# A change to a kernel

A Trainium2 kernel in raw Bass. Each change is traced through the code before it is run; then its result is given, and at the end why.

## The inputs

From the reference program:

~~~python
D_MODEL = 1024
BATCH = 1
SEQ = 512
DEPTH = 2
D_FF = 2816
LN_EPS = 1e-5
RMS_EPS = 1e-6
DEEPNORM_ALPHA = (2 * DEPTH) ** 0.25
DEEPNORM_BETA = (8 * DEPTH) ** -0.25
HALF_STEP = 0.5
N_EVEN = (DEPTH + 1) // 2
N_ODD = DEPTH // 2
NEG = -1e30
BIG = 1e9
ALIBI_MAX_BIAS = 8.0
MLA_HEADS = 8
MLA_Q_RANK = 384
MLA_KV_RANK = 256
MLA_NOPE = 64
MLA_ROPE = 32
MLA_V = 64
ROPE_THETA = 10000.0
MLA_BLOCK = 128
NSA_HEADS = 8
NSA_KV_GROUPS = 2
NSA_HEADS_PER_GROUP = NSA_HEADS // NSA_KV_GROUPS
NSA_HEAD_DIM = 64
CMP_LEN = 32
CMP_STRIDE = 16
CMP_HIDDEN = 256
SEL_BLOCK = 64
SEL_TOPK = 16
WIN = 512
NSA_CHUNK = SEL_BLOCK
DIL_PATTERNS = ((128, 1), (512, 4), (2048, 16))
DIL_GROUPS = 3
DIL_HEADS_PER_GROUP = 4
DIL_HEAD_DIM = 128
DIL_CHUNK = 128
DIL_MAX_WIN = 2048
NSA_KV_WIDTH = NSA_KV_GROUPS * NSA_HEAD_DIM
EVEN_SPLITS = (MLA_Q_RANK, MLA_KV_RANK, MLA_ROPE, NSA_HEADS * NSA_HEAD_DIM) + (NSA_KV_WIDTH,) * 6 + (3 * NSA_HEADS,)
EVEN_IN = sum(EVEN_SPLITS)
~~~

The reference program's inputs, by name, type and shape:

~~~text
x: float32 [1, 512, 1024]
positions: int32 [1, 512]
ln1_g: float32 [2, 1024]
ln1_b: float32 [2, 1024]
ffn1_w_gate: float32 [2, 1024, 2816]
ffn1_w_up: float32 [2, 1024, 2816]
ffn1_w_down: float32 [2, 2816, 1024]
mix_in_even: float32 [1, 1024, 1976]
mla_q_norm: float32 [1, 384]
mla_kv_norm: float32 [1, 256]
mla_w_uq: float32 [1, 384, 768]
mla_w_uk: float32 [1, 256, 512]
mla_w_uv: float32 [1, 256, 512]
nsa_cmp_pos: float32 [1, 32, 64]
nsa_cmp_k_w1: float32 [1, 2048, 256]
nsa_cmp_k_w2: float32 [1, 256, 64]
nsa_cmp_v_w1: float32 [1, 2048, 256]
nsa_cmp_v_w2: float32 [1, 256, 64]
mix_out_even: float32 [1, 1024, 1024]
mix_in_odd: float32 [1, 1024, 4608]
mix_out_odd: float32 [1, 512, 1024]
ln2_g: float32 [2, 1024]
ln2_b: float32 [2, 1024]
ffn2_w_gate: float32 [2, 1024, 2816]
ffn2_w_up: float32 [2, 1024, 2816]
ffn2_w_down: float32 [2, 2816, 1024]
ln3_g: float32 [2, 1024]
ln3_b: float32 [2, 1024]
~~~

## The kernel

This version passes the check below. Parts that the changes do not touch are left out, as marked.

~~~python
from contextlib import ExitStack
import numpy as np
import concourse.bass as bass
from concourse import mybir
F32 = mybir.dt.float32
F32R = mybir.dt.float32r
I32 = mybir.dt.int32
ACT = mybir.ActivationFunctionType
ALU = mybir.AluOpType
AX = mybir.AxisListType
P = 128
D_MODEL, SEQ, DEPTH, D_FF = 1024, 512, 2, 2816
KD = D_MODEL // P
KF = D_FF // P
TT = SEQ // P
ALPHA = (2 * DEPTH) ** 0.25
LN_EPS, RMS_EPS = 1e-5, 1e-6
BIG = 1e30
H = 8
Q_RANK, KV_RANK, NOPE, ROPE = 384, 256, 64, 32
KQ, KV = Q_RANK // P, KV_RANK // P
MLA_SCALE = (NOPE + ROPE) ** -0.5
DH = 64
NSA_SCALE = DH ** -0.5
NC = SEQ // 16 - 1
CMP_K = 16
NB = 2 * NC
DIL = ((128, 1), (512, 4), (2048, 16))
DG, DHEADS = 3, 4
DIL_SCALE = P ** -0.5
NSA_SLOPES = [2.0 ** (-8.0 * (n + 1) / H) for n in range(H)]
DIL_SLOPES = [2.0 ** (-8.0 * (n + 1) / (DG * DHEADS)) for n in range(DG * DHEADS)]
C_INVD, C_RMS_EPS, C_FREQ, C_TURN, C_PHASE, C_QN = range(6)
N_CST = C_QN + H // 2
MAGIC = 1.5 * 2.0 ** 23
# ... lines 36 to 38 left out
PI_SAFE = float(np.nextafter(np.float32(np.pi), np.float32(0)))
class Store:
    pass
RAW, SPLIT = 4, 2
UNIT = KD * P
LEAD = SPLIT
EVEN_IN_UNITS, EVEN_CMP_UNITS, UQ_UNITS = 19, 8, 4
EVEN_UNITS = EVEN_IN_UNITS + EVEN_CMP_UNITS + 2 + UQ_UNITS + KD
ODD_IN_UNITS = 3 * DG * DHEADS
ODD_OUT_UNITS = KD // 2 + 1
ODD_UNITS = ODD_IN_UNITS + ODD_OUT_UNITS
DN_BLOCKS = (8, 7, 7)
DN_STARTS = (0, 8, 15)
FFN_W = [KD * P] * (2 * KF) + [b * P for b in DN_BLOCKS] * KD
VG = 2 * 2 * DH + 24
VG_TILES = ((0, 3), (3, 6), (6, 8))
EVEN_W = ([KD * P] * 16 + [(b - a) * VG for a, b in VG_TILES] + [KD * P] * EVEN_CMP_UNITS + [KV * 512] * 2
          + [2 * KQ * P] * UQ_UNITS + [KD * P] * KD)
ODD_W = [KD * P] * ODD_IN_UNITS + [2 * (DHEADS - 1) * P] * (KD // 2) + [KD * P]
WIDTH = FFN_W + EVEN_W + FFN_W + FFN_W + ODD_W + FFN_W
U_FFN = [0, len(FFN_W) + EVEN_UNITS, 2 * len(FFN_W) + EVEN_UNITS,
         3 * len(FFN_W) + EVEN_UNITS + ODD_UNITS]
U_EVEN = len(FFN_W)
U_ODD = 3 * len(FFN_W) + EVEN_UNITS
N_UNITS = len(WIDTH)
LN_OF_FFN = (0, 2, 3, 5)
GU_STEPS = KF // 2
DN_STEPS = 2
DN_UNITS = 12
def load_unit(sp, t, u, src, width, d=0):
    sp.wait_ge(t.units_split, d + (u + 1))
    sp.dma_start(t.raw[:, u % RAW, :width], src).then_inc(t.raw_landed[u % RAW], 16)
def split_hi(act, t, u, d=0):
    if u >= N_UNITS:
        return
    act.wait_ge(t.raw_landed[u % RAW], d * (16 // RAW) + 16 * (u // RAW + 1))
    act.wait_ge(t.units_used, d + (u + 1))
    act.activation(t.whi[:, u % SPLIT, :WIDTH[u]], t.raw[:, u % RAW, :WIDTH[u]],
                   ACT.Copy).then_inc(t.units_hi, 1)
def split_lo(dve, t, u, d=0):
    if u >= N_UNITS:
        return
    dve.wait_ge(t.units_hi, d + (u + 1))
    dve.tensor_tensor(t.wlo[:, u % SPLIT, :WIDTH[u]], t.raw[:, u % RAW, :WIDTH[u]],
                      t.whi[:, u % SPLIT, :WIDTH[u]].bitcast(F32), ALU.subtract
                      ).then_inc(t.units_split, 1)
def split_ready(pe, t, u, d=0):
    pe.wait_ge(t.units_split, d + (RAW + u + 1))
def used(eng, t, u, d=0):
    eng.wait_ge(t.units_used, d + (SPLIT + u + 1))
def product3(pe, out, wh, wl, xh, xl, start, stop):
    pe.matmul(out, wl, xh, start=start, stop=False)
    pe.matmul(out, wh, xl, start=False, stop=False)
    return pe.matmul(out, wh, xh, start=False, stop=stop)
# ... lines 93 to 105 left out
def first_pair(pe, t, u0, banks, x_ready):
    split_ready(pe, t, u0 + 1)
    for k in range(KD):
        pe.wait_ge(x_ready, k + 1)
        b = slice(k * P, k * P + P)
        for j in range(2):
            s = (u0 + j) % SPLIT
            last = product3(pe, banks[j][:, :], t.whi[:, s, b], t.wlo[:, s, b],
                            t.xh[:, k, :], t.xl[:, k, :], k == 0, k == KD - 1)
            if k == KD - 1:
                last.then_inc(t.units_used, 1)
def ffn_tensor(pe, t, f, x_ready):
    u0, ln = U_FFN[f], LN_OF_FFN[f]
    pe.sem_inc(t.h_mul[f], 2)
    pe.sem_inc(t.z_done[ln], 2)
    def gate_up(j, i):
        split_ready(pe, t, u0 + j, 4 * i)
        if j % 2 == 0:
            pe.wait_ge(t.h_mul[f], 2 * i + (j // 2 + 1))
        for k in range(KD):
            b = slice(k * P, k * P + P)
            s = (u0 + j) % SPLIT
            last = product3(pe, t.bank[j][:, :], t.whi[:, s, b], t.wlo[:, s, b],
                            t.xh[:, k, :], t.xl[:, k, :], k == 0, k == KD - 1)
        last.then_inc(t.units_used, 1)
# ... lines 131 to 137 left out
    with pe.Fori(0, DN_STEPS) as i:
        for j in range(DN_UNITS):
            m, part = divmod(j, 3)
            split_ready(pe, t, u1 + j, DN_UNITS * i)
            if part == 0:
                pe.wait_ge(t.z_done[ln], 4 * i + (m + 1))
            for kk in range(DN_BLOCKS[part]):
                k = DN_STARTS[part] + kk
# ... lines 146 to 155 left out
    def silu(j, i):
        if j % 2 == 0:
            used(act, t, u0 + j, 4 * i)
            act.wait_ge(t.h_mul[f], 2 * i + (j // 2 + 1))
            act.activation(t.sg[:, j // 2, :], t.bank[j][:, :], ACT.Silu).then_inc(t.silu_done[f], 1)
# ... lines 161 to 172 left out
def ffn_vector(dve, t, f):
    u0, u1, ln = U_FFN[f], U_FFN[f] + 2 * KF, LN_OF_FFN[f]
# ... lines 175 to 188 left out
    def residual(j, i):
        m, part = divmod(j, 3)
        if part < 2:
            return
        used(dve, t, u1 + j, DN_UNITS * i)
        dst = bass.ds(4 * i + m, 1)
        dve.scalar_tensor_tensor(t.xt[:, dst, :], t.xt[:, dst, :], 2 * ALPHA,
                                 t.bank[4 + m % 2][:, :].rearrange("p (a n) -> p a n", a=1),
                                 ALU.mult, ALU.add).then_inc(t.z_done[ln], 1)
    with dve.Fori(0, GU_STEPS - 1) as i:
        for j in range(4):
            split_lo(dve, t, u0 + j + LEAD, 4 * i)
            hidden(j, i)
    for j in range(4):
        split_lo(dve, t, u1 - 4 + j + LEAD)
        hidden(j, GU_STEPS - 1)
    with dve.Fori(0, DN_STEPS - 1) as i:
        for j in range(DN_UNITS):
            split_lo(dve, t, u1 + j + LEAD, DN_UNITS * i)
            residual(j, i)
    for j in range(DN_UNITS):
        split_lo(dve, t, u2 - DN_UNITS + j + LEAD)
        residual(j, DN_STEPS - 1)
NORM_SLOTS = 4
KEEP_WARM_BANK = 2
SUMMED = KD - 1
def sums_gpsimd(g, t, ln):
    if ln:
        g.wait_ge(t.maps, 2 * (ln - 1) + 2)
        g.wait_ge(t.norm_b, KD * (ln - 1) + KD)
        g.wait_ge(t.norm_c, KD * (ln - 1) + KD)
    g.memset(t.zsum[:, :], 0.0).then_inc(t.acc[ln], 1)
    g.memset(t.qsum[:, :], 0.0).then_inc(t.acc[ln], 1)
    with g.Fori(0, SUMMED) as m:
        z = t.xt[:, bass.ds(m, 1), :]
        g.wait_ge(t.z_done[ln], m + 3)
        g.wait_ge(t.acc[ln], 3 * m + 2)
        g.tensor_tensor(t.sq3, z, z, ALU.mult).then_inc(t.acc[ln], 1)
        g.tensor_tensor(t.zsum3, t.zsum3, z, ALU.add).then_inc(t.acc[ln], 1)
        g.wait_ge(t.acc[ln], 3 * m + 3)
        g.tensor_tensor(t.qsum3, t.qsum3, t.sq3, ALU.add).then_inc(t.acc[ln], 1)
def keep_warm(pe, t, count):
    for _ in range(count):
        pe.matmul(t.bank[KEEP_WARM_BANK][:, 0:P], t.ones[:, :], t.ident[:, :], start=True, stop=True)
def norm_tensor(pe, t, ln):
    def by_token(bank, at, src):
        for i in range(TT):
            last = pe.matmul(bank[:, at + i:at + i + 1], src[:, i * P:i * P + P],
                             t.cst[:, C_INVD:C_INVD + 1], start=True, stop=True)
        last.then_inc(t.col_sums, 1)
    if ln == 0:
        pe.wait_ge(t.consts_in, t.n_consts)
    pe.wait_ge(t.acc[ln], 2 + 3 * SUMMED)
    by_token(t.bank[6], 0, t.zsum)
    by_token(t.bank[6], 4, t.qsum)
    pe.wait_ge(t.z_done[ln], KD + 2)
    by_token(t.bank[7], 0, t.xt[:, KD - 1, :])
    pe.wait_ge(t.last_sq, ln + 1)
    by_token(t.bank[7], 4, t.sq)
    for n, (b, src) in enumerate(((7, t.zsum), (6, t.sq))):
        if n == 0:
            keep_warm(pe, t, 10)
        pe.wait_ge(t.diag, TT * 2 * ln + TT * (n + 1))
        pe.matmul(t.bank[b][:, :], t.ones[:, :], src[:, :], start=True, stop=True).then_inc(t.maps, 1)
    if ln < 5:
        keep_warm(pe, t, 16)
def norm_scalar(act, t, ln):
    if ln == 0:
        act.wait_ge(t.consts_in, t.n_consts)
    act.wait_ge(t.acc[ln], 2 + 3 * SUMMED)
    act.wait_ge(t.z_done[ln], KD + 2)
    act.activation(t.sq[:, :], t.xt[:, KD - 1, :], ACT.Square).then_inc(t.last_sq, 1)
    act.wait_ge(t.col, 6 * ln + 4)
    act.activation(t.std[:, :], t.var[:, :], ACT.Sqrt).then_inc(t.std_done, 1)
    which, layer = ln % 3, ln // 3
    for k in range(KD):
        act.wait_ge(t.norm_b, KD * ln + k + 1)
        tmp = t.norm_tmp[k % NORM_SLOTS][:, :]
        gain, bias = (t.gains[:, 2 * which + n, layer, k:k + 1] for n in range(2))
        if ln < 5:
            act.activation(t.xh[:, k, :], tmp, ACT.Identity, bias=bias, scale=gain).then_inc(t.x_hi[ln], 1)
        act.activation(t.xt[:, k, :], tmp, ACT.Identity, bias=bias, scale=gain).then_inc(t.norm_c, 1)
def norm_vector(dve, t, ln):
    eps = LN_EPS * (1 if ln % 3 == 1 else 4)
    c = t.col
    dve.wait_ge(t.col_sums, 4 * ln + 2)
    dve.tensor_copy(t.part_stats[:, :], t.bank[6][:, 0:8]).then_inc(c, 1)
    dve.wait_ge(t.col_sums, 4 * ln + 4)
    dve.wait_ge(c, 6 * ln + 1)
    dve.tensor_tensor(t.stats[:, :], t.part_stats[:, :], t.bank[7][:, 0:8], ALU.add).then_inc(c, 1)
    dve.wait_ge(c, 6 * ln + 2)
    dve.tensor_tensor(t.mu2[:, :], t.stats[:, 0:4], t.stats[:, 0:4], ALU.mult).then_inc(c, 1)
    dve.wait_ge(c, 6 * ln + 3)
    dve.scalar_tensor_tensor(t.var[:, :], t.stats[:, 4:8], eps, t.mu2[:, :], ALU.add,
                             ALU.subtract).then_inc(c, 1)
    dve.wait_ge(t.std_done, ln + 1)
    dve.reciprocal(t.rstd[:, :], t.std[:, :]).then_inc(c, 1)
    dve.wait_ge(c, 6 * ln + 5)
    for i in range(TT):
        dve.tensor_scalar(t.zsum[:, i * P:i * P + P], t.ident[:, :], t.rstd[:, i:i + 1], None,
                          ALU.mult).then_inc(t.diag, 1)
    dve.scalar_tensor_tensor(t.nmr[:, :], t.stats[:, 0:4], -1.0, t.rstd[:, :], ALU.mult,
                             ALU.mult).then_inc(c, 1)
    dve.wait_ge(c, 6 * ln + 6)
    for i in range(TT):
        dve.tensor_scalar(t.sq[:, i * P:i * P + P], t.ident[:, :], t.nmr[:, i:i + 1], None,
                          ALU.mult).then_inc(t.diag, 1)
    for k in range(KD + 1):
        if k < KD:
            dve.wait_ge(t.maps, 2 * ln + 1)
            dve.tensor_tensor(t.xt[:, k, :], t.xt[:, k, :], t.bank[7][:, :], ALU.mult).then_inc(t.norm_a, 1)
        if k >= 1:
            n = k - 1
            dve.wait_ge(t.maps, 2 * ln + 2)
            dve.wait_ge(t.norm_a, KD * ln + n + 1)
            if n >= NORM_SLOTS:
                dve.wait_ge(t.norm_c, KD * ln + n - NORM_SLOTS + 1)
            dve.tensor_tensor(t.norm_tmp[n % NORM_SLOTS][:, :], t.xt[:, n, :], t.bank[6][:, :],
                              ALU.add).then_inc(t.norm_b, 1)
def norm_gpsimd(g, t, ln):
    for k in range(KD):
        g.wait_ge(t.norm_c, KD * ln + k + 1)
        g.tensor_tensor(t.xl[:, k, :], t.xt[:, k, :], t.xh[:, k, :].bitcast(F32),
                        ALU.subtract).then_inc(t.x_ready[ln], 1)
def mixer_residual(dve, t, ln, m):
    dve.scalar_tensor_tensor(t.xt[:, m, :], t.xt[:, m, :], ALPHA, t.bank[4 + m % 2][:, :],
                             ALU.mult, ALU.add).then_inc(t.z_done[ln], 1)
T_BANKS = 2
PT_SLOTS = 4
# ... lines 318 to 342 left out
        item.first, item.last, item.fill_end = it["first"], it["last"], it["fill_end"]
# ... lines 344 to 346 left out
def scores_tensor(pe, a, it):
    for f in it.fills:
        if f >= len(a.score):
            pe.wait_ge(a.scores_read, f - len(a.score) + 1)
        runs = [r for r in it.runs if r[0] == f]
        for _, bc, _, w, q, k, _, _ in runs:
            last = pe.matmul(a.score[f % len(a.score)][:, bc:bc + w], q, k, start=True, stop=True)
        last.then_inc(a.scores_ready, 1)
def turn_tensor(pe, a, it, c):
    chunk, _, blocks = it.chunks[c]
    pe.wait_ge(a.probs_ready, it.n + 1)
    if chunk >= T_BANKS:
        pe.wait_ge(a.pt_ready, chunk - T_BANKS + 1)
    for j, (col, w, _) in enumerate(blocks):
        last = pe.transpose(a.turn[chunk % T_BANKS][0:w, j * P:j * P + P],
                            a.s[:, it.n % a.slots, col:col + w], a.ident[:, :])
    last.then_inc(a.turned, 1)
def values_tensor(pe, a, it, c):
    chunk, b0, blocks = it.chunks[c]
    pe.wait_ge(a.pt_ready, chunk + 1)
    ofill, row, rows, slot = it.place
    if it.opens and c == 0 and ofill >= len(a.obank):
        pe.wait_ge(a.o_ready, ofill - len(a.obank) + 1)
    for j, (_, w, v) in enumerate(blocks):
        last = pe.matmul(a.obank[ofill % len(a.obank)][row:row + rows, slot * P:slot * P + P], v,
                         a.pt[0:w, chunk % PT_SLOTS, j * P:j * P + P],
                         start=it.first and b0 + j == 0, stop=it.last and b0 + j == it.n_blocks - 1)
    last.then_inc(a.values_done, 1)
def softmax_max(dve, a, it):
# ... lines 376 to 385 left out
    dve.tensor_reduce(a.nmax[:, it.n % a.slots:it.n % a.slots + 1], a.s[:, it.n % a.slots, 0:it.width],
                      AX.X, ALU.max, negate=True).then_inc(a.max_ready, 1)
def softmax_scale(dve, a, it):
    c = slice(it.n % a.slots, it.n % a.slots + 1)
    dve.wait_ge(a.exp_done, it.n + 1)
    dve.reciprocal(a.inv[:, c], a.den[:, c]).then_inc(a.inv_ready, 1)
def output_lo(dve, a, it):
    f = it.fill_end
    if f is not None:
        dve.wait_ge(a.o_hi, f + 1)
        dve.tensor_tensor(a.ol[:, a.ktile[f], :], a.obank[f % len(a.obank)][:, :],
                          a.oh[:, a.ktile[f], :].bitcast(F32), ALU.subtract).then_inc(a.o_ready, 1)
def exponent(act, a, it):
    c = slice(it.n % a.slots, it.n % a.slots + 1)
    act.wait_ge(a.max_ready, it.n + 1)
    if it.n >= a.slots:
        act.wait_ge(a.inv_ready, it.n - a.slots + 1)
    s = a.s[:, it.n % a.slots, 0:it.width]
    act.activation(s, s, ACT.Exp, bias=a.nmax[:, c], accum_out=a.den[:, c]).then_inc(a.exp_done, 1)
def copy_out(act, a, it):
    for chunk, _, blocks in it.chunks:
        w, cols = blocks[0][1], len(blocks) * P
        act.wait_ge(a.turned, chunk + 1)
        if chunk >= PT_SLOTS:
            act.wait_ge(a.values_done, chunk - PT_SLOTS + 1)
        act.activation(a.pt[0:w, chunk % PT_SLOTS, 0:cols], a.turn[chunk % T_BANKS][0:w, 0:cols],
                       ACT.Copy).then_inc(a.pt_ready, 1)
def output_hi(act, a, it):
    f = it.fill_end
    if f is not None:
        act.wait_ge(a.values_done, it.chunks[-1][0] + 1)
        act.activation(a.oh[:, a.ktile[f], :], a.obank[f % len(a.obank)][:, :], ACT.Copy).then_inc(a.o_hi, 1)
def attention_gpsimd(g, a, items):
    for it in items:
        c = slice(it.n % a.slots, it.n % a.slots + 1)
        s = a.s[:, it.n % a.slots, 0:it.width]
        g.wait_ge(a.inv_ready, it.n + 1)
        g.tensor_scalar(s, s, a.inv[:, c], 1.0, ALU.mult, ALU.mult).then_inc(a.probs_ready, 1)
KPE, XCMP, KSW, QN, VSW, HCMP, UK, HT, UV, KC, VC, UQ = 5, 6, 10, 12, 16, 20, 22, 26, 28, 32, 33, 34
HID = 2 * P
RMS_AFTER = 8
def emptied(n):
    by_scalar = (0 if n < HCMP else 2 if n < HT else 4) + (min(n - UV + 1, TT) // 2 if n >= UV else 0)
    return n + 1 - by_scalar
def shared(n):
    if n < HT:
        return n - UK + 1
    return TT + (n - UV + 1) // 2 if n < KC else TT + TT // 2 + n - UQ + 1
# ... lines 434 to 454 left out
def even_tensor(pe, t, x_ready):
    e = t.even
    def tile(n):
        before = n - 4
        if HCMP <= before < UK:
            pe.wait_ge(e.gelu, before - HCMP + 1)
        elif HT <= before < UV:
            pe.wait_ge(e.gelu, before - HT + 3)
        elif before >= 0:
            pe.wait_ge(e.evac, emptied(before))
            if before >= UK and before not in (KC, VC):
                pe.wait_ge(e.half_out, shared(before))
        return t.bank[n % 4]
    def unit(u):
        split_ready(pe, t, U_EVEN + u)
        s = (U_EVEN + u) % SPLIT
        return t.whi[:, s, :], t.wlo[:, s, :]
# ... lines 472 to 495 left out
    for kind in range(2):
        bank = tile(HCMP + kind)
# ... lines 498 to 507 left out
        bank = tile(UK + m)
# ... lines 509 to 514 left out
    for kind in range(2):
        bank = tile(HT + kind)
# ... lines 517 to 523 left out
        bank = tile(UV + i)
# ... lines 525 to 529 left out
    bank = tile(KC)
    pe.wait_ge(e.gelu, 4)
    for m in range(2):
        last = pe.matmul(bank[:, 0:NB], t.w2k[:, m, :], e.gel[:, 0, m, :], start=m == 0, stop=m == 1)
    last.then_inc(e.tile_done, 1)
    bank = tile(VC)
# ... lines 536 to 557 left out
    for m in range(KD):
        wh, wl = unit(33 + m)
        pe.wait_ge(t.z_done[1], m + 1)
        pe.wait_ge(e.o_ready, KD)
        for k in range(KD):
# ... lines 563 to 566 left out
def even_vector(dve, t):
    e = t.even
    def rope(bank, tab, out):
        dve.tensor_tensor(e.ra[64:96, :], bank[64:96, :], tab[64:96, :], ALU.mult).then_inc(e.rope, 1)
        dve.tensor_tensor(e.rb[64:96, :], bank[96:128, :], tab[96:128, :], ALU.mult).then_inc(e.rope, 1)
        dve.wait_ge(e.rope, 2)
        return dve.tensor_tensor(out, e.ra[64:96, :], e.rb[64:96, :], ALU.add)
    for u in range(EVEN_UNITS - KD):
# ... lines 575 to 619 left out
        elif u == 27:
            dve.wait_ge(e.gate_exp, 1)
            dve.tensor_scalar(e.gate[:, :], e.gate[:, :], 1.0, None, ALU.add).then_inc(e.gate_step, 1)
            dve.wait_ge(e.gate_step, 1)
            dve.reciprocal(e.gate[:, :], e.gate[:, :]).then_inc(e.gate_step, 1)
# ... lines 625 to 672 left out
def even_scalar(act, t):
    e = t.even
    for u in range(EVEN_UNITS - KD):
        if u < 27:
            split_hi(act, t, U_EVEN + u + LEAD)
        if 1 <= u <= KV + KQ:
            x = u - 1
            act.wait_ge(e.evac, x + 1)
            if x >= 3:
                act.wait_ge(e.rms_sum, x - 2)
            act.activation(t.lnbuf[x % 3][:, :], e.craw[:, x, :], ACT.Square).then_inc(e.squared, 1)
        if u == RMS_AFTER:
            for r in range(2):
                act.wait_ge(e.rms_sum, (KV, KV + KQ)[r])
                act.activation(e.rs[:, r, :], t.bank[4 + r][:, :], ACT.Sqrt,
                               bias=t.cst[:, C_RMS_EPS:C_RMS_EPS + 1]).then_inc(e.rms_std, 1)
        if u == RMS_AFTER + 5:
            for x in range(KV + KQ):
# ... lines 691 to 696 left out
        if 19 <= u < 25:
# ... lines 698 to 700 left out
            src = e.qn[:, x, :] if x < 4 else e.kn[:, x - 4, :]
            act.activation(t.xh[:, x, :], src, ACT.Copy).then_inc(e.n_hi, 1)
        if u in (22, 26):
            kind = (u - 22) // 4
# ... lines 705 to 760 left out
def even_gpsimd(g, t):
    e = t.even
    for kind in range(2):
# ... lines 764 to 772 left out
    for x in range(6):
        g.wait_ge(e.n_hi, x + 1)
        src = e.qn[:, x, :] if x < 4 else e.kn[:, x - 4, :]
        g.tensor_tensor(t.xl[:, x, :], src, t.xh[:, x, :].bitcast(F32), ALU.subtract).then_inc(e.n_lo, 1)
    g.wait_ge(e.n_lo, 6)
    for h in range(H):
        c = slice(*((64, 96), (96, 128))[h % 2])
        g.wait_ge(e.evac, emptied(UQ + h))
        if h:
            g.wait_ge(e.q_rot, h)
        g.tensor_tensor(e.qt[64:96, h, :], e.ra[c, :], e.rb[c, :], ALU.add).then_inc(e.q_rot, 1)
    g.wait_ge(e.q_rot, H)
    even_attention_gpsimd(g, t)
EARLY = 3
S_LEAD = 4
V_LAG = 2
TURN_LAG = 5
COPY_LAG, HI_LAG = 3, 8
SUM_LAG, LO_LAG = 6, 9
S_SLOTS, COLS, ACC_SLOTS = 5, 8, 4
def even_items(t):
    e = t.even
    items = []
    def add(q, k, d, coef, width, blocks, side, branch, gate, group, tile, group_end, needs, skip=0):
        it = Store()
        it.n, it.slot = len(items), slice(len(items) % COLS, len(items) % COLS + 1)
        it.q, it.k, it.d, it.coef, it.width = q, k, d, coef, width
        it.blocks, it.side, it.branch, it.gate, it.skip = blocks, side, branch, gate, skip
        it.group, it.tile, it.group_end, it.needs = group, tile, group_end, needs
        items.append(it)
# ... lines 803 to 821 left out
    for h in range(H):
        for i in reversed(range(TT)):
            L = (i + 1) * P
# ... lines 825 to 831 left out
def even_scores(pe, e, it):
    bank = e.score[it.n % len(e.score)]
    if it.n >= len(e.score):
        pe.wait_ge(e.min_ready, it.n - len(e.score) + 1)
    for sem, value in it.needs:
        pe.wait_ge(sem, value)
    cols = it.k[0].shape[-1]
    product3(pe, bank[:, 0:cols], it.q[0], it.q[1], it.k[0], it.k[1], True, True
             ).then_inc(e.scores_ready, 1)
# ... lines 841 to 843 left out
    def turn(it):
        pe.wait_ge(e.exp_done, it.n + 1)
        if it.n >= T_BANKS:
            pe.wait_ge(e.pt_ready, it.n - T_BANKS + 1)
        for j, (w, _) in enumerate(it.blocks):
            last = pe.transpose(e.turn[it.n % T_BANKS][0:w, j * P:j * P + P],
                                e.s[:, it.n % S_SLOTS, j * P:j * P + w], t.ident[:, :])
        last.then_inc(e.turned, 1)
    def values(it):
        pe.wait_ge(e.pt_ready, it.n + 1)
        if it.n >= 2:
            pe.wait_ge(e.summed, it.n - 1)
        for j, (w, v) in enumerate(it.blocks):
            last = pe.matmul(e.obank[it.n % 2][:, 0:DH], e.pt[0:w, it.n % PT_SLOTS, j * P:j * P + P], v,
                             start=j == 0, stop=j == len(it.blocks) - 1)
        last.then_inc(e.values_done, 1)
    def turn_sum(it):
        if it.group_end:
            pe.wait_ge(e.summed, it.n + 1)
            f, order = divmod(it.group, TT)
            i = it.tile
            if order == 0 and f:
                pe.wait_ge(e.o_ready, f)
            pe.transpose(e.outbank[:, i * P:i * P + P], e.acc[:, it.group % ACC_SLOTS, :],
                         t.ident[:, :]).then_inc(e.sum_turned, 1)
# ... lines 869 to 891 left out
def even_minimum(dve, e, it):
    if it.n >= S_SLOTS:
        dve.wait_ge(e.turned, it.n - S_SLOTS + 1)
    if it.n >= COLS:
        dve.wait_ge(e.exp_done, it.n - COLS + 1)
    dve.wait_ge(e.scores_ready, it.n + 1)
    dve.tensor_tensor_reduce(e.s[:, it.n % S_SLOTS, 0:it.width],
                             e.score[it.n % len(e.score)][:, it.skip:it.skip + it.width], it.d, it.coef, 3e38,
                             ALU.add, ALU.min, e.nmax[:, it.slot]).then_inc(e.min_ready, 1)
def even_factor(dve, e, it):
    dve.wait_ge(e.exp_done, it.n + 1)
    one = dve.reciprocal(e.inv[:, it.slot], e.den[:, it.slot])
    if it.gate is None:
        one.then_inc(e.inv_ready, 2)
    else:
        one.then_inc(e.inv_ready, 1)
        dve.wait_ge(e.inv_ready, 2 * it.n + 1)
        dve.tensor_tensor(e.inv[:, it.slot], e.inv[:, it.slot], it.gate, ALU.mult).then_inc(e.inv_ready, 1)
def even_attention_vector(dve, t):
    e = t.even
    items = e.items
    def add(it):
        dve.wait_ge(e.values_done, it.n + 1)
        dve.wait_ge(e.inv_ready, 2 * it.n + 2)
        acc = e.acc[:, it.group % ACC_SLOTS, it.side * DH:it.side * DH + DH]
        out = e.obank[it.n % 2][:, 0:DH]
        if it.branch == 0:
            if it.group >= ACC_SLOTS:
                dve.wait_ge(e.sum_turned, it.group - ACC_SLOTS + 1)
            dve.tensor_scalar(acc, out, e.inv[:, it.slot], None, ALU.mult).then_inc(e.summed, 1)
        else:
            dve.wait_ge(e.summed, it.n)
            dve.scalar_tensor_tensor(acc, out, e.inv[:, it.slot], acc, ALU.mult, ALU.add
                                     ).then_inc(e.summed, 1)
    def lo(it):
        f, order = divmod(it.group, TT)
        if it.group_end and order == TT - 1:
            dve.wait_ge(e.o_hi, f + 1)
            dve.tensor_tensor(e.out_l[f], e.outbank[:, :], e.out_h[f].bitcast(F32), ALU.subtract
                              ).then_inc(e.o_ready, 1)
# ... lines 932 to 942 left out
def even_exp(act, e, it):
    act.wait_ge(e.min_ready, it.n + 1)
    if it.n >= COLS:
        act.wait_ge(e.inv_ready, 2 * (it.n - COLS) + 1)
    s = e.s[:, it.n % S_SLOTS, 0:it.width]
    act.activation(s, s, ACT.Exp, bias=e.nmax[:, it.slot], scale=-1.0,
                   accum_out=e.den[:, it.slot]).then_inc(e.exp_done, 1)
# ... lines 950 to 952 left out
    def copy(it):
        w, cols = it.blocks[0][0], len(it.blocks) * P
        act.wait_ge(e.turned, it.n + 1)
        if it.n >= PT_SLOTS:
            act.wait_ge(e.values_done, it.n - PT_SLOTS + 1)
        act.activation(e.pt[0:w, it.n % PT_SLOTS, 0:cols], e.turn[it.n % T_BANKS][0:w, 0:cols],
                       ACT.Copy).then_inc(e.pt_ready, 1)
    def hi(it):
        f, order = divmod(it.group, TT)
        if it.group_end and order == TT - 1:
            act.wait_ge(e.sum_turned, it.group + 1)
            act.activation(e.out_h[f], e.outbank[:, :], ACT.Copy).then_inc(e.o_hi, 1)
# ... lines 965 to 974 left out
    def halves(full, hi, lo):
        nonlocal steps
        if steps:
            g.wait_ge(e.mla_step, steps)
        g.tensor_scalar(hi, full, 1.0, 1.0, ALU.mult, ALU.mult).then_inc(e.mla_step, 1)
        g.wait_ge(e.mla_step, steps + 1)
        g.tensor_tensor(lo, full, hi.bitcast(F32), ALU.subtract).then_inc(e.mla_step, 1)
        steps += 2
# ... lines 983 to 996 left out
HEAD_UNITS = 2 * DG
V_UNITS = 4 * DG
BEFORE = 2
BETWEEN = (2, 1, 1) + (1, 2, 2, 1) * (DHEADS - 2)
def odd_units_between(n):
    first = HEAD_UNITS + BEFORE + sum(BETWEEN[:n])
    return range(first, first + (BETWEEN[n] if n < len(BETWEEN) else 0))
def odd_pairs_between(n):
    v = n - (DHEADS - 1) * TT
    return range(v, v + 1) if v >= 0 else range(0)
def odd_sync(sp, t):
    for u in range(ODD_UNITS):
        if u == 6:
            used(sp, t, U_ODD)
            for n in range(DG):
                sp.dma_start(t.odd.dist[n][:, :, :], t.dil_mask[n]).then_inc(t.masks_in[1], 16)
        if u < V_UNITS:
            src = t.od_v[u]
        else:
            src = t.od_qk[u - V_UNITS] if u < ODD_IN_UNITS else t.od_out[u - ODD_IN_UNITS] if u < ODD_UNITS - 1 else t.od_last
        load_unit(sp, t, U_ODD + u, src, ODD_W[u])
ODD_BANKS = (3, 4)
IN_EVACS = DG * TT + HEAD_UNITS * DHEADS
def odd_tensor(pe, t, x_ready):
# ... lines 1021 to 1036 left out
    def unit(u):
        split_ready(pe, t, U_ODD + V_UNITS + u)
        s = (U_ODD + V_UNITS + u) % SPLIT
        bank = t.bank[ODD_BANKS[u % 2]]
        pe.wait_ge(o.evac, DG * TT + max(u - 1, 0))
        for k in range(KD):
            b = slice(k * P, k * P + P)
            last = product3(pe, bank[:, :], t.whi[:, s, b], t.wlo[:, s, b], t.xh[:, k, :],
                            t.xl[:, k, :], k == 0, k == KD - 1)
        last.then_inc(t.units_used, 1)
# ... lines 1047 to 1066 left out
    for it in o.items:
        last = len(it.chunks) - 1
# ... lines 1069 to 1077 left out
                pe.wait_ge(o.evac, DG * TT + HEAD_UNITS * ((it.n + 2) // TT + 1))
            scores_tensor(pe, o, o.items[it.n + 2])
        for v in odd_pairs_between(it.n):
            pair(v)
    pe.sem_inc(t.z_done[4], 2)
    u = U_ODD + ODD_UNITS - 1
    split_ready(pe, t, u)
    pe.wait_ge(o.evac, IN_EVACS + KD)
    pe.wait_ge(o.o_ready, DHEADS)
    for m in range(KD):
        b = slice(m * P, m * P + P)
        pe.wait_ge(t.z_done[4], m + 1)
        product3(pe, t.bank[ODD_BANKS[m % 2]][:, :], t.whi[:, u % SPLIT, b], t.wlo[:, u % SPLIT, b],
                 o.oh[:, DHEADS - 1, :], o.ol[:, DHEADS - 1, :], True, True
                 ).then_inc(t.units_used if m == KD - 1 else o.tile_done, 1)
def odd_vector(dve, t):
    o = t.odd
    for u in range(V_UNITS):
        split_lo(dve, t, U_ODD + u + LEAD)
        if u % 4 == 3:
            used(dve, t, U_ODD + u)
            for i in range(TT):
                dve.tensor_copy(o.v[:, i, u // 4, :], t.bank[4 * (u // 4 % 2) + i][:, :]).then_inc(o.evac, 1)
    def unit(u):
        hp, r = divmod(u, HEAD_UNITS)
        kind, grp = divmod(r, DG)
        bank, side = t.bank[ODD_BANKS[u % 2]], hp % 2
        if hp >= 2 and r == 0:
            dve.wait_ge(o.scores_ready, o.items[TT * (hp - 1) - 1].fills[-1] + 1)
        used(dve, t, U_ODD + V_UNITS + u)
        if kind == 0:
            last = dve.tensor_scalar(o.q[:, side, grp, :], bank[:, :], DIL_SCALE, None, ALU.mult)
        else:
            last = dve.tensor_copy(o.k[:, side, grp, :], bank[:, :])
        last.then_inc(o.evac, 1)
        split_lo(dve, t, U_ODD + V_UNITS + u + LEAD)
    def pair(v):
        u = U_ODD + ODD_IN_UNITS + v
        for half in range(2):
            m = 2 * v + half
            if half:
                used(dve, t, u)
            else:
                dve.wait_ge(o.tile_done, v + 1)
            dve.scalar_tensor_tensor(t.xt[:, m, :], t.xt[:, m, :], ALPHA, t.bank[ODD_BANKS[m % 2]][:, :],
                                     ALU.mult, ALU.add).then_inc(o.evac, 1)
        split_lo(dve, t, u + LEAD)
    for u in range(HEAD_UNITS):
        unit(u)
    dve.wait_ge(t.dist_step, (4 + 2 * DG) * TT)
    softmax_max(dve, o, o.items[0])
    softmax_scale(dve, o, o.items[0])
    for u in range(HEAD_UNITS, HEAD_UNITS + BEFORE):
        unit(u)
    for it in o.items:
        if it.n + 1 < len(o.items):
            softmax_max(dve, o, o.items[it.n + 1])
            softmax_scale(dve, o, o.items[it.n + 1])
        for u in odd_units_between(it.n):
            unit(u)
        output_lo(dve, o, it)
        for v in odd_pairs_between(it.n):
            pair(v)
    u = U_ODD + ODD_UNITS - 1
    dve.wait_ge(o.evac, IN_EVACS + KD)
    for m in range(KD):
        if m == KD - 1:
            used(dve, t, u)
        else:
            dve.wait_ge(o.tile_done, KD // 2 + m + 1)
        dve.tensor_tensor(t.xt[:, m, :], t.xt[:, m, :], t.bank[ODD_BANKS[m % 2]][:, :],
                          ALU.add).then_inc(t.z_done[4], 1)
    split_lo(dve, t, u + LEAD)
def odd_scalar(act, t):
    o = t.odd
    for u in range(V_UNITS + HEAD_UNITS):
        split_hi(act, t, U_ODD + u + LEAD)
    exponent(act, o, o.items[0])
    for u in range(HEAD_UNITS, HEAD_UNITS + BEFORE):
        split_hi(act, t, U_ODD + V_UNITS + u + LEAD)
    for it in o.items:
        copy_out(act, o, it)
        if it.n + 1 < len(o.items):
            exponent(act, o, o.items[it.n + 1])
        for u in odd_units_between(it.n):
            split_hi(act, t, U_ODD + V_UNITS + u + LEAD)
        output_hi(act, o, it)
        for v in odd_pairs_between(it.n):
            split_hi(act, t, U_ODD + ODD_IN_UNITS + v + LEAD)
    split_hi(act, t, U_ODD + ODD_UNITS - 1 + LEAD)
def odd_keys(g, i):
    first = max(i * P - DIL[g][0], 0)
    return first, (i + 1) * P - first
def odd_gpsimd(g, t):
    o = t.odd
    for n in range(DG):
        distances_gpsimd(g, t, o.dist[n], (t.masks_in[1], 48), lambda i: odd_keys(n, i)[1],
                         lambda i: t.pos_k[:, odd_keys(n, i)[0]:(i + 1) * P])
    attention_gpsimd(g, o, o.items)
def odd_items(t):
    o = t.odd
    raw = []
    for hp in range(DHEADS):
        for i in reversed(range(TT)):
            runs, blocks, side = [], [], hp % 2
            for n in range(DG):
                first, w = odd_keys(n, i)
                runs.append((o.q[:, side, n, i * P:i * P + P], o.k[:, side, n, first:first + w], o.dist[n][:, i, 0:w],
                             -DIL_SLOPES[n * DHEADS + hp], w))
                blocks += [(P, o.v[:, j, n, hp * P:hp * P + P]) for j in range(first // P, i + 1)]
            raw.append(dict(runs=runs,
                            blocks=blocks, place=(hp, 0, P, i), first=True, last=True,
                            opens=i == TT - 1, fill_end=hp if i == 0 else None))
    return plan_items(raw)
def start_vector(dve, t):
    c, ang, turns = t.setup, t.lnbuf[0], t.lnbuf[1]
    dve.wait_ge(t.consts_in, t.n_consts)
    def step(n, ins):
        ins.then_inc(c, 1)
        dve.wait_ge(c, n)
# ... lines 1198 to 1210 left out
def start_scalar(act, t):
    act.wait_ge(t.setup, 10)
    act.activation(t.rope_k[:, :], t.lnbuf[0][:, :], ACT.Sin).then_inc(t.sin_done, 1)
def input_hi(act, t):
    for k in range(KD):
        act.wait_ge(t.x_in[k], 16)
        act.activation(t.xh[:, k, :], t.xt[:, k, :], ACT.Copy).then_inc(t.in_hi, 1)
def input_lo(g, t):
    for k in range(KD):
        g.wait_ge(t.in_hi, k + 1)
        g.tensor_tensor(t.xl[:, k, :], t.xt[:, k, :], t.xh[:, k, :].bitcast(F32),
                        ALU.subtract).then_inc(t.in_ready, 1)
def trunk(nc, d, out):
# ... lines 1224 to 1232 left out
    with ExitStack() as ctx:
        def sb(name, shape, dtype=F32, scope=ctx):
            return scope.enter_context(nc.sbuf_tensor(name, shape, dtype))
        def sem(name):
            return ctx.enter_context(nc.semaphore(name))
        def sems(name, n):
            return [sem(f"{name}_{i}") for i in range(n)]
        t.xt = sb("xt", [P, KD, SEQ])
        t.xh = sb("xh", [P, KD, SEQ], F32R)
        t.xl = sb("xl", [P, KD, SEQ], F32R)
        t.raw = sb("raw", [P, RAW, UNIT])
        t.whi = sb("whi", [P, SPLIT, UNIT], F32R)
        t.wlo = sb("wlo", [P, SPLIT, UNIT], F32R)
        t.rope_k = sb("rope_k", [P, SEQ])
        t.rope_q = sb("rope_q", [P, SEQ])
        t.pos_k = sb("pos_k", [P, SEQ])
        t.neg_pos_q = sb("neg_pos_q", [P, TT])
        t.dist = sb("dist", [P, SEQ])
        t.pos_ki = t.dist[:, :].bitcast(I32)
        t.pos_qi = sb("pos_qi", [P, TT], I32)
        t.zsum, t.qsum, t.sq = t.lnbuf = [sb(n, [P, SEQ]) for n in ("zsum", "qsum", "sq")]
        t.norm_tmp = (t.dist, t.qsum, t.zsum, t.sq)
        t.zsum3, t.qsum3, t.sq3 = (b[:, :].rearrange("p (a n) -> p a n", a=1) for b in t.lnbuf)
        t.ident = sb("ident", [P, P])
        t.ones = sb("ones", [P, P])
        t.ones_kv = sb("ones_kv", [P, P])
        t.ones_q = sb("ones_q", [P, P])
        t.gains = sb("gains", [P, 6, DEPTH, KD])
        t.rms_g = sb("rms_g", [P, KV + KQ])
        t.w2k = sb("w2k", [P, 2, P])
        t.w2v = sb("w2v", [P, 2, DH])
        t.cmp_pos = sb("cmp_pos", [P, CMP_K])
        t.cst = sb("cst", [P, N_CST])
        t.cmp_valid = sb("cmp_valid", [P, 1])
        t.stats = sb("stats", [P, 2 * TT])
        t.part_stats = sb("part_stats", [P, 2 * TT])
        t.mu2, t.var, t.std, t.rstd, t.nmr = (sb(n, [P, TT]) for n in ("mu2", "var", "std", "rstd", "nmr"))
        small = [(t.cst[:, :], d["c_cst"]), (t.pos_qi[:, :], d["c_pos_q"]), (t.pos_ki, d["c_pos_k"]),
                 (t.ident[:, :], d["c_ident"]), (t.gains[:, :, :, :], d["c_gains"]),
                 (t.ones[:, :], d["c_ones"]), (t.ones_kv[:, :], d["c_ones_kv"]), (t.ones_q[:, :], d["c_ones_q"]),
# ... lines 1273 to 1319 left out
        e.out_l = [t.xl[:, 6, :], t.xl[:, 7, :], e.out2[:, 2, :], e.out2[:, 3, :]] + [t.xl[:, f, :] for f in range(4)]
        e.acc = e.ra[:, :].rearrange("p (a n) -> p a n", a=ACC_SLOTS)
        o = t.odd = Store()
        o.ident, o.slots = t.ident, 3
        with ExitStack() as scope:
            o.q = sb("o_q", [P, 2, DG, SEQ], F32, scope)
            o.k = sb("o_k", [P, 2, DG, SEQ], F32, scope)
            o.v = sb("o_v", [P, TT, DG, DHEADS * P], F32, scope)
            o.dist = [sb(f"o_dist{n}", [P, TT, 2 * P if n == 0 else SEQ], F32, scope) for n in range(DG)]
            o.s = sb("o_s", [P, o.slots, 10 * P], F32, scope)
            o.pt = sb("o_pt", [P, PT_SLOTS, 4 * P], F32, scope)
            o.oh = sb("o_oh", [P, DHEADS, SEQ], F32R, scope)
            o.ol = sb("o_ol", [P, DHEADS, SEQ], F32R, scope)
            o.nmax, o.den, o.inv = (sb(n, [P, o.slots], F32, scope) for n in ("o_nmax", "o_den", "o_inv"))
        o.ktile = [0, 1, 2, 3]
        t.bank = [ctx.enter_context(nc.psum_tensor(f"bank{i}", [P, 512], F32)) for i in range(8)]
        e.score, e.turn, e.outbank, e.obank = t.bank[4:7], (t.bank[7], t.bank[3]), t.bank[2], t.bank[0:2]
        o.score, o.obank, o.turn = t.bank[0:3], t.bank[5:6], t.bank[6:8]
        t.consts_in, t.out_stored = sem("consts_in"), sem("out_stored")
        t.setup, t.sin_done, t.in_hi, t.in_ready = (sem(n) for n in ("setup", "sin_done", "in_hi", "in_ready"))
        t.units_hi, t.units_split, t.units_used = (sem(n) for n in ("units_hi", "units_split", "units_used"))
        t.dist_step = sem("dist_step")
        t.x_in, t.raw_landed, t.masks_in = sems("x_in", KD), sems("raw_landed", RAW), sems("masks_in", 2)
        t.h_mul, t.h_hi, t.h_ready, t.silu_done = (sems(n, 4) for n in ("h_mul", "h_hi", "h_ready", "silu_done"))
        t.z_done, t.acc = (sems(n, 6) for n in ("z_done", "acc"))
        t.x_hi, t.x_ready = (sems(n, 6) for n in ("x_hi", "x_ready"))
        t.col_sums, t.col, t.std_done, t.last_sq, t.diag, t.maps = (sem(n) for n in (
            "col_sums", "col", "std_done", "last_sq", "diag", "maps"))
        t.norm_a, t.norm_b, t.norm_c = (sem(n) for n in ("norm_a", "norm_b", "norm_c"))
        for a, name in ((e, "e"), (o, "o")):
            a.scores_ready, a.exp_done, a.inv_ready = (sem(f"{name}_{n}") for n in ("scores_ready", "exp_done", "inv_ready"))
            a.turned, a.pt_ready, a.values_done = (sem(f"{name}_{n}") for n in ("turned", "pt_ready", "values_done"))
            a.o_hi, a.o_ready, a.evac = (sem(f"{name}_{n}") for n in ("o_hi", "o_ready", "evac"))
        e.min_ready, e.summed, e.sum_turned = (sem("e_" + n) for n in ("min_ready", "summed", "sum_turned"))
        o.scores_read, o.max_ready, o.probs_ready = (sem("o_" + n) for n in ("scores_read", "max_ready", "probs_ready"))
        e.tile_done, e.squared, e.rms_sum, e.rms_std, e.rms_inv = (sem("e_" + n) for n in (
            "tile_done", "squared", "rms_sum", "rms_std", "rms_inv"))
        e.c_full, e.c_hi, e.c_lo, e.b_full, e.b_hi, e.b_lo = (sem("e_" + n) for n in (
            "c_full", "c_hi", "c_lo", "b_full", "b_hi", "b_lo"))
        e.gelu, e.gate_exp, e.gate_step, e.rope, e.q_rot, e.half_out = (sem("e_" + n) for n in (
            "gelu", "gate_exp", "gate_step", "rope", "q_rot", "half_out"))
        e.n_hi, e.n_lo, e.kc_hi, e.mla_step, e.mla_split = (sem("e_" + n) for n in (
            "n_hi", "n_lo", "kc_hi", "mla_step", "mla_split"))
        o.tile_done = sem("o_tile_done")
        e.items, o.items = even_items(t), odd_items(t)
        block = ctx.enter_context(nc.Block())
        @block.sync
        def _(sp):
            ffn_sync(sp, t, 0)
            even_sync(sp, t)
            ffn_sync(sp, t, 1)
            ffn_sync(sp, t, 2)
            odd_sync(sp, t)
            ffn_sync(sp, t, 3)
            for k in range(KD):
                sp.wait_ge(t.norm_c, KD * 5 + k + 1)
                sp.dma_start(out[k], t.xt[:, k, :]).then_inc(t.out_stored, 16)
            sp.wait_ge(t.out_stored, 16 * KD)
        @block.tensor
# ... lines 1379 to 1393 left out
        def _(act):
            for k in range(KD):
                act.dma_start(t.xt[:, k, :], t.x_t[k]).then_inc(t.x_in[k], 16)
            for u in range(LEAD):
                split_hi(act, t, u)
# ... lines 1399 to 1431 left out
        def _(g):
            for dst, src in small:
                g.dma_start(dst, src).then_inc(t.consts_in, 16)
            input_lo(g, t)
            g.wait_ge(t.setup, 11)
            sums_gpsimd(g, t, 0)
            norm_gpsimd(g, t, 0)
            even_gpsimd(g, t)
            sums_gpsimd(g, t, 1)
            norm_gpsimd(g, t, 1)
            sums_gpsimd(g, t, 2)
            norm_gpsimd(g, t, 2)
            sums_gpsimd(g, t, 3)
            norm_gpsimd(g, t, 3)
            odd_gpsimd(g, t)
            sums_gpsimd(g, t, 4)
            norm_gpsimd(g, t, 4)
            sums_gpsimd(g, t, 5)
def constants():
    q, k = np.arange(SEQ)[:, None], np.arange(SEQ)[None, :]
    by_tile = lambda m: np.ascontiguousarray(
        np.where(m, 0.0, BIG).astype(np.float32).reshape(TT, P, -1).transpose(1, 0, 2))
    tri = np.zeros((P, SEQ), np.float32)
    tri[:, SEQ - P:] = np.where(np.arange(P)[:, None] >= np.arange(P)[None, :], 0.0, BIG)
    win = np.zeros((P, TT, 2 * P), np.float32)
    full = by_tile((q >= k) & (q - k <= DIL[0][0]))
    for i in range(TT):
        first, w = odd_keys(0, i)
        win[:, i, :w] = full[:, i, first:first + w]
    half = ROPE // 2
    freq = (10000.0 ** (-np.arange(half, dtype=np.float32) / half)).astype(np.float32)
    cst = np.zeros((P, N_CST), np.float32)
    for m in range(H // 2):
        cst[:64, C_QN + m], cst[64:, C_QN + m] = (-NSA_SCALE / NSA_SLOPES[h] for h in (m, 4 + m))
    cst[:, C_INVD] = 1 / D_MODEL
    cst[:, C_RMS_EPS] = RMS_EPS
    cst[:, C_FREQ] = np.tile(freq, P // half)
    turn = np.zeros(P)
    turn[64:96], turn[96:112] = 0.25, 0.5
    cst[:, C_TURN] = turn
    cst[:, C_PHASE] = 2 * np.pi * turn
    return {
        "c_cst": cst, "c_ident": np.eye(P, dtype=np.float32),
        "c_ones": np.ones((P, P), np.float32),
        "c_ones_kv": np.full((P, P), 1 / KV_RANK, np.float32),
        "c_ones_q": np.full((P, P), 1 / Q_RANK, np.float32),
        "c_cmp_valid": (np.arange(P) >= 31).astype(np.float32)[:, None],
        "tri_mask": tri, "causal_mask": by_tile(q >= k),
        "cmp_mask": by_tile(16 * np.arange(NC)[None, :] + 31 <= q),
        "dil_mask0": win, "dil_mask1": by_tile((q >= k) & ((q - k) % DIL[1][1] == 0)),
        "dil_mask2": by_tile((q >= k) & ((q - k) % DIL[2][1] == 0)),
    }
def blocks(w):
    k, m = w.shape
    return np.ascontiguousarray(w.reshape(k // P, P, m // P, P).transpose(2, 1, 0, 3)).reshape(m // P, P, -1)
def rows(w):
    k, m = w.shape
    return np.ascontiguousarray(w.reshape(k // P, P, m).transpose(1, 0, 2)).reshape(P, -1)
# ... lines 1490 to 1503 left out
    cut = np.split(w, np.cumsum([Q_RANK, KV_RANK, ROPE, H * DH] + [2 * DH] * 6), axis=1)
# ... lines 1505 to 1537 left out
def build(nc, arrays):
    d = {n: nc.dram_tensor(n, a.shape, mybir.dt.from_np(a.dtype), kind="ExternalInput").ap()
         for n, a in arrays.items()}
    for n in ("w_gate", "w_up", "w_down"):
        d[n] = [d[f"{n}{f}"] for f in range(4)]
    d["dil_mask"] = [d[f"dil_mask{n}"] for n in range(DG)]
    out = nc.dram_tensor("out_t", (KD, P, SEQ), F32, kind="ExternalOutput").ap()
    trunk(nc, d, out)
def kernel(**inputs):
    import concourse.bacc as bacc
    from concourse.bass_utils import run_bass_kernel_spmd
    arrays = {**layouts({n: np.asarray(v) for n, v in inputs.items()}), **constants()}
    nc = bacc.Bacc("TRN2", target_bir_lowering=False, num_devices=1)
    build(nc, arrays)
    r = run_bass_kernel_spmd(nc, [arrays], core_ids=[0])
    out = np.asarray(r.results[0]["out_t"]).reshape(D_MODEL, SEQ)
    return np.ascontiguousarray(out.T)[None]
~~~

## The check

Each version is built for the chip and then run in the instruction-level simulator with its race detector on. The run must end, and the outputs must be finite and agree with the reference within bounds. A version can fail by a data race, a semaphore race, a deadlock, NaN or inf, wrong values, a read of memory that it has not written, or a refusal by the build. The simulator fills memory that was never written with NaN and refuses most reads of bytes that still belong to an earlier tile.

## Change 1, to the kernel above

~~~diff
--- before.py
+++ after.py
@@ -211,6 +211,7 @@
         residual(j, DN_STEPS - 1)
 NORM_SLOTS = 4
 KEEP_WARM_BANK = 2
+DIRECT = 4
 SUMMED = KD - 1
 def sums_gpsimd(g, t, ln):
     if ln:
@@ -238,13 +239,29 @@
         last.then_inc(t.col_sums, 1)
     if ln == 0:
         pe.wait_ge(t.consts_in, t.n_consts)
+    if ln == DIRECT:
+        norm_maps(pe, t, ln)
+        return
     pe.wait_ge(t.acc[ln], 2 + 3 * SUMMED)
     by_token(t.bank[6], 0, t.zsum)
     by_token(t.bank[6], 4, t.qsum)
     pe.wait_ge(t.z_done[ln], KD + 2)
     by_token(t.bank[7], 0, t.xt[:, KD - 1, :])
-    pe.wait_ge(t.last_sq, ln + 1)
+    pe.wait_ge(t.last_sq, ln + 1 - (ln > DIRECT))
     by_token(t.bank[7], 4, t.sq)
+    norm_maps(pe, t, ln)
+def direct_sums(pe, t, kind, m):
+    if kind:
+        pe.wait_ge(t.direct_sq, m + 1)
+    else:
+        pe.wait_ge(t.z_done[DIRECT], m + 3)
+    src = t.direct_slots[m % 4] if kind else t.xt[:, m, :]
+    for i in range(TT):
+        at = (4 * kind + i) * KD + m
+        last = pe.matmul(t.bank[6][:, at:at + 1], src[:, i * P:i * P + P],
+                         t.cst[:, C_INVD:C_INVD + 1], start=True, stop=True)
+    last.then_inc(t.direct_summed, 1)
+def norm_maps(pe, t, ln):
     for n, (b, src) in enumerate(((7, t.zsum), (6, t.sq))):
         if n == 0:
             keep_warm(pe, t, 10)
@@ -255,9 +272,16 @@
 def norm_scalar(act, t, ln):
     if ln == 0:
         act.wait_ge(t.consts_in, t.n_consts)
-    act.wait_ge(t.acc[ln], 2 + 3 * SUMMED)
-    act.wait_ge(t.z_done[ln], KD + 2)
-    act.activation(t.sq[:, :], t.xt[:, KD - 1, :], ACT.Square).then_inc(t.last_sq, 1)
+    if ln == DIRECT:
+        for m in range(KD):
+            act.wait_ge(t.z_done[ln], m + 3)
+            if m >= 4:
+                act.wait_ge(t.direct_summed, 2 * m - 5)
+            act.activation(t.direct_slots[m % 4][:, :], t.xt[:, m, :], ACT.Square).then_inc(t.direct_sq, 1)
+    else:
+        act.wait_ge(t.acc[ln], 2 + 3 * SUMMED)
+        act.wait_ge(t.z_done[ln], KD + 2)
+        act.activation(t.sq[:, :], t.xt[:, KD - 1, :], ACT.Square).then_inc(t.last_sq, 1)
     act.wait_ge(t.col, 6 * ln + 4)
     act.activation(t.std[:, :], t.var[:, :], ACT.Sqrt).then_inc(t.std_done, 1)
     which, layer = ln % 3, ln // 3
@@ -271,11 +295,17 @@
 def norm_vector(dve, t, ln):
     eps = LN_EPS * (1 if ln % 3 == 1 else 4)
     c = t.col
-    dve.wait_ge(t.col_sums, 4 * ln + 2)
-    dve.tensor_copy(t.part_stats[:, :], t.bank[6][:, 0:8]).then_inc(c, 1)
-    dve.wait_ge(t.col_sums, 4 * ln + 4)
-    dve.wait_ge(c, 6 * ln + 1)
-    dve.tensor_tensor(t.stats[:, :], t.part_stats[:, :], t.bank[7][:, 0:8], ALU.add).then_inc(c, 1)
+    if ln == DIRECT:
+        dve.wait_ge(t.direct_summed, 2 * KD)
+        dve.tensor_reduce(t.stats[:, :], t.bank[6][:, 0:8 * KD].rearrange("p (a n) -> p a n", n=KD), AX.X,
+                          ALU.add).then_inc(c, 2)
+    else:
+        before = ln - (ln > DIRECT)
+        dve.wait_ge(t.col_sums, 4 * before + 2)
+        dve.tensor_copy(t.part_stats[:, :], t.bank[6][:, 0:8]).then_inc(c, 1)
+        dve.wait_ge(t.col_sums, 4 * before + 4)
+        dve.wait_ge(c, 6 * ln + 1)
+        dve.tensor_tensor(t.stats[:, :], t.part_stats[:, :], t.bank[7][:, 0:8], ALU.add).then_inc(c, 1)
     dve.wait_ge(c, 6 * ln + 2)
     dve.tensor_tensor(t.mu2[:, :], t.stats[:, 0:4], t.stats[:, 0:4], ALU.mult).then_inc(c, 1)
     dve.wait_ge(c, 6 * ln + 3)
@@ -1090,6 +1120,12 @@
         product3(pe, t.bank[ODD_BANKS[m % 2]][:, :], t.whi[:, u % SPLIT, b], t.wlo[:, u % SPLIT, b],
                  o.oh[:, DHEADS - 1, :], o.ol[:, DHEADS - 1, :], True, True
                  ).then_inc(t.units_used if m == KD - 1 else o.tile_done, 1)
+        if m >= 2:
+            direct_sums(pe, t, 0, m - 2)
+        if m >= 3:
+            direct_sums(pe, t, 1, m - 3)
+    for kind, m in ((0, KD - 2), (1, KD - 3), (0, KD - 1), (1, KD - 2), (1, KD - 1)):
+        direct_sums(pe, t, kind, m)
 def odd_vector(dve, t):
     o = t.odd
     for u in range(V_UNITS):
@@ -1252,6 +1288,7 @@
         t.pos_qi = sb("pos_qi", [P, TT], I32)
         t.zsum, t.qsum, t.sq = t.lnbuf = [sb(n, [P, SEQ]) for n in ("zsum", "qsum", "sq")]
         t.norm_tmp = (t.dist, t.qsum, t.zsum, t.sq)
+        t.direct_slots = (t.zsum, t.qsum, t.sq, t.dist)
         t.zsum3, t.qsum3, t.sq3 = (b[:, :].rearrange("p (a n) -> p a n", a=1) for b in t.lnbuf)
         t.ident = sb("ident", [P, P])
         t.ones = sb("ones", [P, P])
@@ -1345,6 +1382,7 @@
         t.x_hi, t.x_ready = (sems(n, 6) for n in ("x_hi", "x_ready"))
         t.col_sums, t.col, t.std_done, t.last_sq, t.diag, t.maps = (sem(n) for n in (
             "col_sums", "col", "std_done", "last_sq", "diag", "maps"))
+        t.direct_sq, t.direct_summed = sem("direct_sq"), sem("direct_summed")
         t.norm_a, t.norm_b, t.norm_c = (sem(n) for n in ("norm_a", "norm_b", "norm_c"))
         for a, name in ((e, "e"), (o, "o")):
             a.scores_ready, a.exp_done, a.inv_ready = (sem(f"{name}_{n}") for n in ("scores_ready", "exp_done", "inv_ready"))
@@ -1444,7 +1482,6 @@
             sums_gpsimd(g, t, 3)
             norm_gpsimd(g, t, 3)
             odd_gpsimd(g, t)
-            sums_gpsimd(g, t, 4)
             norm_gpsimd(g, t, 4)
             sums_gpsimd(g, t, 5)
 def constants():
~~~

### Trace

1. The diff, in order.
- New constant `DIRECT = 4`, the norm after the odd mixer.
- `norm_tensor`: for ln 4 it calls `norm_maps` and returns. The `last_sq` count is lowered by one for ln 5.
- New `direct_sums`: PE writes single columns `(4*kind+i)*KD+m` of bank 6. It reads `t.xt` or a slot, waits on `z_done[4]` or `direct_sq`, and increments `direct_summed`.
- `norm_scalar`: for ln 4, eight Squares go into `direct_slots[m % 4]` and increment `direct_sq`.
- `norm_vector`: for ln 4, one `tensor_reduce` of bank 6 columns 0:64 goes into `stats`, with `c` += 2. `col_sums` counts shift for ln 5.
- `odd_tensor`: `direct_sums` calls are put inside and after the final m loop.
- `trunk`: `direct_slots` and two semaphores. `sums_gpsimd(g, t, 4)` is removed.

2. Counts around the skipped work. `col_sums` gets 4 per norm (four `by_token` calls) and none for ln 4, so ln 5 sees 16 before it starts. `4 * before + 2` = 18 and `4 * before + 4` = 20 fit. `last_sq` gets 4 from ln 0..3, so ln 5 must reach 5, and `ln + 1 - 1` = 5. `c` needs 6 per norm: 2 + mu2 + var + reciprocal + nmr = 6. `diag` and `maps` are unchanged. These counts agree.

3. Column layout. Kind 0, i = 0, m = 0 goes to column 0; kind 1, i = 3, m = 7 goes to 7*8+7 = 63. The view of 0:64 as `(a n)` with n = 8 gives eight sums of eight, an output of [128, 8] matching `stats`. Each matmul has `start=True`, which clears the bank's written bits but not its data, as the Trainium skill's PSUM page states. None of these columns accumulates, so earlier columns keep their values. All 64 columns are written before `direct_summed` reaches 16.

4. Bank 6 before the sums. It is `o.turn[0]`, read by ACT in `copy_out`. Could a copy still be running? `values_tensor` has `pe.wait_ge(a.pt_ready, chunk + 1)`, and the final block waits `o.o_ready` at DHEADS = 4, which follows `o_hi` and `values_done` of the last fill. The copies are therefore finished when PE reaches the m loop.

5. Slot reuse and the `direct_summed` order. PE's order is m=2: (0,0)→1; m=3: (0,1)→2, (1,0)→3; m=4: 4, (1,1)→5; m=5: 6, (1,2)→7; m=6: 8, (1,3)→9; m=7: 10, (1,4)→11; tail (0,6)→12, (1,5)→13, (0,7)→14, (1,6)→15, (1,7)→16. ACT at m=4 waits `2*m-5` = 3, exactly (1,0); at m=7 it waits 9, exactly (1,3). The final 16 equals `2 * KD`. The slots are guarded correctly.

6. Removed `sums_gpsimd(4)` carried waits on `maps` 8, `norm_b` 32, `norm_c` 32, the `z_done[4]` waits and the `acc[4]` increments. The readers of `acc[4]` in `norm_tensor` and `norm_scalar` are both bypassed. ACT now overwrites `zsum`, `qsum`, `sq` and `dist`, whose last norm 3 readers were PE's maps (DVE waited for them) and ACT itself. Whether the hidden `distances_gpsimd` touches these buffers is not shown. `xt` sources for kind 0 are covered by `z_done[4]` at m + 3: DVE's tile m gives 2 + m + 1.

7. Who posts `direct_sq`, and when can ACT get there? PE at m=3 executes `direct_sums(pe, t, 1, 0)`, which begins with `pe.wait_ge(t.direct_sq, 1)`. The only increments are in `norm_scalar` for ln 4. The ACT call order is left out, but that function works on the output of the odd mixer, and ACT's share of the mixer, `odd_scalar`, supplies the weight halves and probabilities that produce it. It must therefore come after `odd_scalar`. The last line of `odd_scalar` is `split_hi(act, t, U_ODD + ODD_UNITS - 1 + LEAD)`.

8. What that line waits for. With LEAD = 2, u = U_ODD + ODD_UNITS + 1. This is below `N_UNITS`, because `WIDTH` ends with another `FFN_W`, so there is no early return. It then executes `act.wait_ge(t.units_used, d + (u + 1))` with d = 0, a threshold of U_ODD + ODD_UNITS + 2.
The last odd unit is L = U_ODD + ODD_UNITS - 1. `used` for it waits `SPLIT + L + 1` = U_ODD + ODD_UNITS + 2, the same value. So ACT's split waits until PE has finished with unit L, which is also slot logic: unit L + 2 goes into the same `whi` slot as L.

9. When PE marks L as used. In the final loop the increment is `.then_inc(t.units_used if m == KD - 1 else o.tile_done, 1)`. Only m = 7 increments `units_used`; m = 0..6 increment `o.tile_done`. Could the threshold be met sooner through an extra count in the hidden start code or `pair`? DVE's `used(dve, t, u)` before its m = 7 read rests on the very same threshold, and that wait is what orders its read of bank 4 behind the m = 7 product. The printed convention of SPLIT + u + 1 per unit admits no spare count.

10. Run of the end of the odd mixer.
- PE: m=0 and m=1 products go out on `z_done[4]` = 2. m=2 waits for 3, supplied by DVE tile 0, then runs (0,0).
- m=3: `z_done[4]` ≥ 4 comes from DVE tile 1; the product is issued; (0,1) runs; (1,0) waits for `direct_sq` ≥ 1.
- ACT: sits in `split_hi` of unit L + 2, waiting for the m = 7 increment.
- DVE: handles tiles 2 and 3, then waits for `o.tile_done` ≥ 4 + 4 + 1 = 9, which PE's m=4 would supply.
- PE cannot pass to m=4, since its waits are in its queue order.
The cycle is PE (1,0) → ACT Square 0 → ACT `split_hi` L+2 → PE m=7 product → PE (1,0). No other engine increments `direct_sq`, and every schedule meets it.

11. Could the earlier `split_hi` calls hold ACT sooner and change the picture? The split of L + 1 waits for unit L - 1, the last `pair` unit. PE issues that before the final block, so ACT proceeds to the last split and stops there.

12. Weighing. Columns, bank reuse, slot guards and semaphore counts for norms 4 and 5 all come out consistent. The call for kind 1 inside the m loop does not: it makes PE depend on ACT work queued behind a split that needs the same PE loop to end. This is certain and occurs before `stats` of norm 4 is formed. The forecast is a run that stops with PE, ACT and DVE waiting on each other.

Verdict before the run: it deadlocks (chance of passing: 3 in 100).

### Result

The version deadlocked.

~~~text
DeadlockException: Deadlock detected!
simulate(): machine quiescent with 60 timeline(s) still parked — deadlock:
  core 0 I-12517: parked on SemWait { wait: SyncWait { sync_type: semaphore, id: 221, ant_name: Some("o_tile_done"), wait_mode: sem_ge_imm, wait_value: Some(9), wait_reg: None }, receive_overhead_ns: 7 }
  core 0 I-13329: parked on SemWait { wait: SyncWait { sync_type: semaphore, id: 174, ant_name: Some("norm_c"), wait_mode: sem_ge_imm, wait_value: Some(33), wait_reg: None }, receive_overhead_ns: 35 }
[cut]
~~~

## Trying a fix

Step 10 found it: the message's `o_tile_done` 9 is DVE's tile 4, behind PE's `direct_sq` wait. The parked `norm_c` 33 is GpSimd's norm 4, a consequence. The Squares must precede ACT's split of L+2; moving that split keeps the interleaved sums.

~~~diff
--- before.py
+++ after.py
@@ -279,4 +279,5 @@
                 act.wait_ge(t.direct_summed, 2 * m - 5)
             act.activation(t.direct_slots[m % 4][:, :], t.xt[:, m, :], ACT.Square).then_inc(t.direct_sq, 1)
+        split_hi(act, t, U_ODD + ODD_UNITS - 1 + LEAD)
     else:
         act.wait_ge(t.acc[ln], 2 + 3 * SUMMED)
@@ -1201,5 +1202,4 @@
         for v in odd_pairs_between(it.n):
             split_hi(act, t, U_ODD + ODD_IN_UNITS + v + LEAD)
-    split_hi(act, t, U_ODD + ODD_UNITS - 1 + LEAD)
 def odd_keys(g, i):
     first = max(i * P - DIL[g][0], 0)
~~~

ACT reaches Square 0 once DVE finishes tile 0, so PE passes m = 3. Square 7 follows the m = 7 product, so the moved split finds its `units_used` count met, and DVE's `split_lo` comes after all `z_done[4]` increments. Counts and split order stay the same if, as is likely, nothing stands between `odd_scalar` and `norm_scalar` for norm 4. A hidden user of the slots is the remaining risk. Chance of passing: 88 in 100.

The patched version passed the check.

The patched version passed the check, and the forecast held; it was not run on a chip. The patch cures the cycle and keeps the interleaved sums. Not all the Squares had to precede the split, as the try said: PE needs only Squares 0 to 3 before the m = 7 product. The split now also follows Squares 4 to 7, so its chance to overlap DVE's tile 7 is given up. The forecast guessed at ACT's left-out call order; the pass proves only that this order works.

## Why change 1 failed

The rule comes from the code: each queue runs its waits in order, so work that one queue waits for must not stand behind a wait that only later work of the waiting queue meets, here a later trip of the same loop.

Before the change the last loop of `odd_tensor` waited for no Square: PE first waited for ACT's norm 4 work at `last_sq` in `norm_tensor`, after the m = 7 product.

The Trainium skill's page on debugging hangs lists an unsatisfiable set of semaphore waits as a cause of hangs, so a chip would hang too (not run).

The trace in hindsight. The forecast was right. Steps 7 to 10 are the deciding ones and hold. Step 7 inferred the scalar call order from left-out lines; the deadlock and the patched version's pass agree with it. Step 9 relied on the count convention where the tensor queue's `pair` code is left out, and DVE's stop at tile 4 agrees with it. Step 6 left open whether `distances_gpsimd` touches the slots; the failing run does not settle that, but the patched version uses the same slots and its run showed no race.

To carry over. When a change makes one queue wait, in the middle of a loop, for work posted by another, list every wait ahead of that work on the other queue and check that none needs, directly or through a third queue, anything that the first queue issues after its new wait, such as a later trip of the same loop.
